# A change to a kernel

A Trainium2 kernel in Tile for eight cores. Each change is traced through the code before it is run; then its result is given, and at the end why.

## The inputs

From the reference program:

~~~python
D_MODEL = 1024
BATCH = 1
SEQ = 2048
DEPTH = 1
CTX_LEN = 256
GRID_W = 64
ROPE_THETA = 10000.0
Q_BLOCK = 128
LN_EPS = 1e-5
RMS_EPS = 1e-6
SUBLN_EPS = 1e-5
MLA_HEADS = 8
MLA_NOPE = 64
MLA_ROPE = 32
MLA_V = 64
MLA_Q_LORA = 384
MLA_KV_LORA = 256
MLA_WIDTH = MLA_HEADS * MLA_V
MLA_SCALE = (MLA_NOPE + MLA_ROPE) ** -0.5
DIFF_HEADS = 4
DIFF_HD = 64
DIFF_WIDTH = DIFF_HEADS * 2 * DIFF_HD
DIFF_SCALE = DIFF_HD ** -0.5
IN_SPLITS = (
    MLA_Q_LORA,
    MLA_KV_LORA,
    MLA_ROPE,
    MLA_WIDTH,
    DIFF_WIDTH,
    DIFF_WIDTH,
    DIFF_WIDTH,
    DIFF_WIDTH,
    2 * D_MODEL,
)
N_IN = sum(IN_SPLITS)
IN_OFFSETS = tuple(int(o) for o in np.cumsum(IN_SPLITS)[:-1])
ALPHA = (2 * DEPTH) ** 0.25
BETA = (8 * DEPTH) ** -0.25
kernel_name = "hybrid_mla_diffattn_dit_layer"
_drawn_inputs = setup_float32
def setup_float32(seed: int = 0) -> dict:
    key = jax.random.key(0)
    ks = jax.random.split(key, 20)
    nrm = lambda k, shape, s: jax.random.normal(k, shape, jnp.float32) * s
    L, D = DEPTH, D_MODEL
    return {
        "x": nrm(ks[0], (BATCH, SEQ, D), 1.0),
        "c": nrm(ks[1], (BATCH, D), 1.0),
        "ctx": nrm(ks[2], (BATCH, CTX_LEN, D), 1.0),
        "c_ctx": nrm(ks[3], (D,), 1.0),
        "w_mod": nrm(ks[4], (L, D, 3 * D), 0.5 * D ** -0.5),
        "b_mod": nrm(ks[5], (L, 3 * D), 0.01),
        "w_in": nrm(ks[6], (L, D, N_IN), D ** -0.5),
        "mla_q_norm": 1.0 + nrm(ks[7], (L, MLA_Q_LORA), 0.01),
        "mla_kv_norm": 1.0 + nrm(ks[8], (L, MLA_KV_LORA), 0.01),
        "w_uq": nrm(ks[9], (L, MLA_Q_LORA, MLA_HEADS * (MLA_NOPE + MLA_ROPE)), MLA_Q_LORA ** -0.5),
        "w_ukv": nrm(ks[10], (L, MLA_KV_LORA, MLA_HEADS * (MLA_NOPE + MLA_V)), MLA_KV_LORA ** -0.5),
        "diff_lambda": nrm(ks[11], (L, 4, DIFF_HD), 0.1),
        "diff_subln": 1.0 + nrm(ks[12], (L, 2 * DIFF_HD), 0.01),
        "w_oa": nrm(ks[13], (L, MLA_WIDTH, D), BETA * MLA_WIDTH ** -0.5),
        "w_ob": nrm(ks[14], (L, DIFF_WIDTH, D), BETA * DIFF_WIDTH ** -0.5),
        "w_out": nrm(ks[15], (L, D, D), BETA * D ** -0.5),
        "ln_g": 1.0 + nrm(ks[16], (L, D), 0.01),
        "ln_b": nrm(ks[17], (L, D), 0.01),
    }
def setup_float32(seed=0):
    import zlib
    import numpy as np
    out = dict(_drawn_inputs(seed))
    spreads = {}
    factors = {'ctx': 8.0,
     'c_ctx': 8.0,
     'b_mod': 8.0,
     'mla_q_norm': 8.0,
     'mla_kv_norm': 8.0,
     'w_uq': 8.0,
     'w_ukv': 6.794,
     'diff_lambda': 8.0,
     'diff_subln': 64.0,
     'w_oa': 6.748,
     'ln_g': 31.871,
     'ln_b': 32.84,
     'w_ob': 3.148}
    for name, (base, spread) in spreads.items():
        noise = np.random.default_rng([zlib.crc32(name.encode()), seed]).standard_normal(out[name].shape)
        drawn = base * np.exp(spread * noise) if base else spread * noise
        out[name] = __import__('jax').numpy.asarray(drawn.astype(out[name].dtype))
    for name, factor in factors.items():
        out[name] = (out[name] * factor).astype(out[name].dtype)
    return out
def setup_inputs():
    return {k: jnp.asarray(v).astype(jnp.bfloat16) for k, v in setup_float32(0).items()}
~~~

## The kernel

This version passes the check below. Parts that the changes do not touch are left out, as marked.

~~~python
import numpy as np
from contextlib import ExitStack
from concourse import mybir
import concourse.bass as bass
from concourse.kernels.custom_comms.mesh import tile_mesh_allgather_device, tile_mesh_alltoall_device
F32 = mybir.dt.float32
R32 = mybir.dt.float32r
BF = mybir.dt.bfloat16
ACT = mybir.ActivationFunctionType
ALU = mybir.AluOpType
AX = mybir.AxisListType
ALL = ("core_a", "core_b", "hbm")
GROUPS = [list(range(8))]
MLA_SCALE = 96.0 ** -0.5
DIFF_SCALE = 64.0 ** -0.5
ALPHA = 2.0 ** 0.25
def input_shard_spec():
    return {
        "x": (None, ALL, None),
        "w_mod": (None, None, ALL),
        "b_mod": (None, ALL),
    }
def _rope_rows(d_dim, half, tok):
    inv = 10000.0 ** (-np.arange(half, dtype=np.float64) / half)
    pos = [tok // 64, tok % 64]
    ang = np.zeros((d_dim, len(tok)))
    for d in range(d_dim):
        ang[d] = pos[d // (2 * half)] * inv[d % half]
    return np.cos(ang), np.sin(ang)
def _rope_perm(d_dim, half):
    p = np.zeros((d_dim, d_dim))
    for d in range(d_dim):
        if d % (2 * half) < half:
            p[d + half, d] = -1.0
        else:
            p[d - half, d] = 1.0
    return p
def kernel(tc, ins, outs):
    import ml_dtypes
# ... lines 40 to 43 left out
    for r in range(8):
# ... lines 45 to 47 left out
        td.append(np.tile(np.stack([cd, sd], 1)[:, :, None, :], (2, 1, 2, 1)))
        tq.append(np.tile(np.stack([cq_, sq_], 1), (4, 1, 1)))
# ... lines 50 to 55 left out
    cst_d = nc.inline_tensor(cst.astype(bf16), name="cst_d")
    w_in = ins["w_in"][0].rearrange("(k p) n -> p k n", p=128)
    E = mybir.EngineType
    with ExitStack() as st:
        per = st.enter_context(tc.sbuf_pool(name="per", bufs=1, side="left"))
        wgp = st.enter_context(tc.sbuf_pool(name="wgp", bufs=4, side="left"))
        wk = st.enter_context(tc.sbuf_pool(name="wk", bufs=2, side="left"))
        PE_ = tc.sbuf_pool(name="pe", bufs=1, side="right")
        pe = PE_.__enter__()
        WS = tc.sbuf_pool(name="wsm", bufs=3, side="right")
        wsm = WS.__enter__()
        PA = tc.sbuf_pool(name="pa", bufs=1, side="right")
        pa_ = PA.__enter__()
        PG = tc.psum_pool(name="psg0", bufs=8)
        psg0 = PG.__enter__()
        gen_pool = [psg0]
        MS = tc.manual_schedule(engines={E.PE, E.DVE, E.Activation, E.Pool, E.SP})
        MS.__enter__()
        pid = nc.sync.partition_id()
        pid_pe = nc.tensor.partition_id()
        pid_act = nc.scalar.partition_id()
        def gen(shape, dtype=F32, name="g"):
            return gen_pool[0].tile(shape, dtype, name=name, tag="g")
        def wtile(n, name="wg"):
            return wgp.tile([128, 8, n], BF, name=name, tag="wg")
        def stile(shape, name):
            return wsm.tile(shape, BF, name=name, tag="ws")
        def hold(t, src):
            nc.vector.tensor_copy(t, src)
        cin = per.tile([128, 2, 8], BF, name="cin")
        nc.sync.dma_start(out=cin[:, 0, :], in_=ins["c"][0].rearrange("(p k) -> p k", k=8))
        nc.sync.dma_start(out=cin[:, 1, :], in_=ins["c_ctx"].rearrange("(p k) -> p k", k=8))
        bm = per.tile([1, 384], BF, name="bm")
        nc.sync.dma_start(out=bm[:], in_=ins["b_mod"][0:1, :])
        wm = stile([128, 8, 384], "wm")
        nc.sync.dma_start(out=wm[:], in_=ins["w_mod"][0].rearrange("(p k) n -> p k n", k=8))
        xo = per.tile([128, 2, 1024], BF, name="xo")
        nc.sync.dma_start(out=xo[:], in_=ins["x"][0].rearrange("(i p) d -> p i d", p=128))
        cstb = per.tile([128, 3, 128], BF, name="cstb")
        nc.sync.dma_start(out=cstb[:], in_=cst_d[:, :, :])
        idb, prd = cstb[:, 0, :], cstb[:, 1, :]
        co = pa_.tile([128, 2, 1024], BF, name="co")
        nc.sync.dma_start(out=co[:], in_=ins["ctx"][0].rearrange("(i p) d -> p i d", p=128))
        QTd = per.tile([128, 2048], BF, name="QTd")
        KTd = per.tile([128, 2304], BF, name="KTd")
        Vd = per.tile([128, 18, 129], BF, name="Vd")
        QT = per.tile([97, 2048], R32, name="QT")
        KT = per.tile([97, 2304], R32, name="KT")
        Vm = per.tile([128, 18, 65], BF, name="Vm")
        onf = pe.tile([128, 768], F32, name="onf")
        nc.gpsimd.memset(onf[:], 1.0)
        one4 = per.tile([1, 2, 2], BF, name="one4")
        nc.vector.memset(one4[:], 0.0)
        nc.vector.memset(one4[:, :, 0:1], 1.0)
        onesb = per.tile([128, 128], BF, name="onesb")
        nc.vector.memset(onesb[:], 1.0)
        nc.vector.memset(Vd[:, 0:2, 128:129], 1.0)
        nc.vector.memset(Vm[:, 0:2, 64:65], 1.0)
        nc.vector.memset(QTd[64:128, :], 0.0)
        nc.vector.memset(KTd[64:128, :], 1.0)
        ones = pe.tile([128, 2], R32, name="ones")
        nc.vector.tensor_copy(ones[:], onf[:, 0:2])
        th = per.tile([128, 2, 8], F32, name="th")
        nc.scalar.activation(th[:], cin[:], ACT.Tanh, scale=0.5)
        s2 = per.tile([128, 2, 8], F32, name="s2")
        nc.vector.scalar_tensor_tensor(s2[:], th[:], 1.0, cin[:], op0=ALU.add, op1=ALU.mult)
        nc.vector.tensor_scalar(s2[:], s2[:], 0.5, None, op0=ALU.mult)
        sc = per.tile([128, 8, 2, 2], BF, name="sc")
        nc.vector.tensor_copy(sc[:, :, :, 0], s2[:].rearrange("p v k -> p k v"))
        nc.vector.tensor_tensor(sc[:, :, :, 1], s2[:].rearrange("p v k -> p k v"), sc[:, :, :, 0], op=ALU.subtract)
        for j in range(3):
            nc.vector.tensor_copy(KT[96:97, j * 768:(j + 1) * 768], onf[96:97, :])
        pm = gen([128, 3, 2, 2])
        for j in range(3):
# ... lines 130 to 132 left out
        m6 = per.tile([128, 3, 2], F32, name="m6")
        nc.vector.tensor_reduce(m6[:], pm[:], axis=AX.X, op=ALU.add)
        mod8 = per.tile([128, 8, 6], F32, name="mod8")
        tile_mesh_allgather_device(tc, mod8[:], m6[:].rearrange("p j v -> p (j v)"), "R p f -> S p R f", replica_groups=GROUPS)
        src = m6[0:1, 0, 0:1]
        qnb = pe.tile([128, 5], BF, name="qnb")
        wc1 = stile([128, 8, 288], "wc1")
        wc2 = stile([128, 8, 384], "wc2")
        tabd = pe.tile([128, 2, 2, 256], BF, name="tabd")
        tabq = pe.tile([128, 2, 256], F32, name="tabq")
# ... lines 143 to 156 left out
        idf = per.tile([128, 128], F32, name="idf")
        nc.vector.tensor_copy(idf[:], idb)
        prq = pe.tile([128, 128], R32, name="prq")
        nc.vector.tensor_copy(prq[:], cstb[:, 2, :])
        xT = pa_.tile([128, 2, 8, 128], BF, name="xT")
        cT = pa_.tile([128, 2, 8, 128], BF, name="cT")
# ... lines 163 to 172 left out
        mod = per.tile([128, 24, 2], F32, name="mod")
        nc.vector.tensor_copy(mod[:].rearrange("p b v -> p (b v)"), mod8[:].rearrange("p r s -> p (r s)"))
        nc.vector.tensor_scalar(mod[:, 8:16, :], mod[:, 8:16, :], 1.0, None, op0=ALU.add)
        wcR = pa_.tile([128, 8, 672], R32, name="wcR")
        hr = pa_.tile([128, 8, 512], R32, name="hr")
        hball = per.tile([128, 8, 512], BF, name="hball")
# ... lines 179 to 185 left out
        craw = pa_.tile([128, 2, 512], F32, name="craw")
# ... lines 187 to 193 left out
        for t in range(2):
            csq = wk.tile([128, 512], R32, name="csq", tag="w1")
# ... lines 196 to 198 left out
        kraw = pa_.tile([128, 256], R32, name="kraw")
# ... lines 200 to 204 left out
        qn = pe.tile([128, 5], F32, name="qn")
        nc.vector.tensor_copy(qn[:], qnb[:])
        cqR = pe.tile([128, 3, 256], R32, name="cqR")
        csqq = []
        for t in range(3):
# ... lines 210 to 212 left out
            csq = wk.tile([128, 256], R32, name="csq", tag=("w2", "w2", "w3")[t])
# ... lines 214 to 224 left out
        ka = pa_.tile([128, 256], F32, name="ka")
        kb = pa_.tile([128, 256], F32, name="kb")
        krs = pe.tile([128, 256], R32, name="krs")
        def rsqrt(dst, src, n, eps, t):
            I32 = mybir.dt.int32
            x = src
            if n is not None:
                nc.vector.tensor_scalar(t[1], src, 1.0 / n, eps, op0=ALU.mult, op1=ALU.add)
                x = t[1]
            nc.vector.tensor_scalar(dst.bitcast(I32), x.bitcast(I32), 1, None, op0=ALU.logical_shift_right)
            nc.vector.tensor_scalar(dst.bitcast(I32), dst.bitcast(I32), -1, 0x5F3759DF, op0=ALU.mult, op1=ALU.add)
            for _ in range(3):
                nc.vector.scalar_tensor_tensor(t[0], dst, -0.5, x, op0=ALU.mult, op1=ALU.mult)
                nc.vector.tensor_tensor(t[0], t[0], dst, op=ALU.mult)
                nc.vector.scalar_tensor_tensor(dst, t[0], 1.5, dst, op0=ALU.add, op1=ALU.mult)
        sK = pe.tile([64, 8, 256], BF, name="sK")
        sQ = pe.tile([64, 8, 256], BF, name="sQ")
        sV = pe.tile([128, 8, 2, 129], BF, name="sV")
        sMV = pe.tile([128, 8, 2, 65], BF, name="sMV")
        nc.gpsimd.memset(sV[:, :, :, 128:129], 1.0)
        nc.gpsimd.memset(sMV[:, :, :, 64:65], 1.0)
        def qk_mm(w, jj):
            pq_ = gen([128, 2, 256])
            for b in range(2):
                j = 2 * jj + b
                for k in range(8):
                    nc.tensor.matmul(pq_[:, b, :], w[:, k, j * 128:(j + 1) * 128], hball[:, k, 256:512], start=(k == 0), stop=(k == 7))
            qk = wk.tile([128, 2, 256], BF, name="qk", tag="w1")
            nc.scalar.copy(qk[:], pq_[:])
            t1 = wk.tile([128, 2, 256], BF, name="t1", tag="w2")
            nc.vector.tensor_tensor(t1[:], qk[:], tabd[:, 0], op=ALU.mult)
            return qk, t1, jj
        def qk_rope(st_, dst):
            qk, t1, jj = st_
            pr = gen([128, 2, 256])
            nc.tensor.matmul(pr[:], prd, qk[:], start=True, stop=True)
            t2 = wk.tile([128, 2, 256], BF, name="t2", tag="w3")
            nc.vector.tensor_tensor(t2[:], pr[:], tabd[:, 1], op=ALU.mult)
            for o in range(2):
                nc.vector.tensor_tensor(dst[:, 4 * jj + o:4 * jj + o + 3:2, :], t1[64 * o:64 * o + 64], t2[64 * o:64 * o + 64], op=ALU.add)
# ... lines 265 to 268 left out
        rc6 = pe.tile([128, 3, 6], F32, name="rc6")
# ... lines 270 to 275 left out
        for i in range(6):
            dg = pa_.tile([128, 128], F32, name=f"dgr{i}")
# ... lines 278 to 285 left out
        ckv = pe.tile([128, 2, 512], R32, name="ckv")
        for t in range(2):
            nc.vector.scalar_tensor_tensor(ckv[:, t, :], craw[:, t, :], qn[:, 3 + t:4 + t], rkv[:], op0=ALU.mult, op1=ALU.mult)
        rq = pe.tile([128, 256], F32, name="rq")
# ... lines 290 to 296 left out
        PS = tc.sbuf_pool(name="ps", bufs=1, side="right")
        ps_ = PS.__enter__()
        sMK = ps_.tile([64, 8, 256], R32, name="sMK")
        sMQ = ps_.tile([96, 8, 256], R32, name="sMQ")
        wcr = ps_.tile([128, 2, 128], R32, name="wcr")
        nc.scalar.copy(wcr[:], wukv[:, :, bass.ds(pid_act, 1), :].rearrange("p k o n -> p k (o n)"))
        wuqR = ps_.tile([128, 3, 768], R32, name="wuqR")
        wukvR = ps_.tile([128, 2, 1024], R32, name="wukvR")
# ... lines 305 to 309 left out
        for k in range(3):
            nc.gpsimd.tensor_copy(wuqR[:, k, 0:256].rearrange("p (h n) -> p h n", h=8), wuq[:, k, :, 64:96])
            nc.gpsimd.tensor_copy(wuqR[:, k, 256:768].rearrange("p (h n) -> p h n", h=8), wuq[:, k, :, 0:64])
        def v_mm(t):
            pv = gen([128, 4, 128])
            for k in range(8):
                nc.tensor.matmul(pv[:].rearrange("p a b -> p (a b)"), hball[:, k, 256 + t * 128:384 + t * 128], wdv[:, k, :], start=(k == 0), stop=(k == 7))
            nc.scalar.copy(sV[:, 0::2, t, 0:128], pv[:])
            nc.vector.tensor_copy(sV[:, 1::2, t, 0:128], pv[:])
        v_mm(0)
        qk_rope(b1, sQ)
        v_mm(1)
        def exchange(pairs):
            with tc.collective(replica_groups=GROUPS, shared_outs=[o for o, _ in pairs], sems=len(pairs)) as cc:
                for (o, i), sem in zip(pairs, cc.sems):
                    if len(i.shape) == 3:
                        cc.remote_dma_broadcast_einops(o, i, remote_sem=sem, rearrange="R p S f -> S p R f")
                    else:
                        cc.remote_dma_broadcast_einops(o, i, remote_sem=sem, repeat="R p f -> S p R f")
                for (o, _), sem in zip(pairs, cc.sems):
                    cc.wait_inc(sem, 16, acquire=[o])
# ... lines 331 to 333 left out
        for jj in range(2):
# ... lines 335 to 341 left out
        for t in range(2):
# ... lines 343 to 345 left out
            nc.scalar.copy(sMV[:, :, t, 0:64], pv[:])
        pr_ = gen([128, 2, 256])
        for b in range(2):
            for k in range(3):
                nc.tensor.matmul(pr_[:, b, :], wuqR[:, k, b * 128:(b + 1) * 128], cqR[:, k, :], start=(k == 0), stop=(k == 2))
        qraw = wk.tile([128, 2, 256], R32, name="qraw", tag="w1")
        nc.scalar.copy(qraw[:], pr_[:])
        rqt = ps_.tile([128, 2, 2, 256], F32, name="rqt")
# ... lines 354 to 356 left out
        ta = wk.tile([128, 2, 256], F32, name="ta", tag="w2")
        nc.vector.tensor_tensor(ta[:], qraw[:], rqt[:, 0], op=ALU.mult)
        pns = []
        for jj in range(2):
            pn = gen([128, 2, 256])
            for b in range(2):
                j = 2 * jj + b
                for k in range(3):
                    nc.tensor.matmul(pn[:, b, :], wuqR[:, k, 256 + j * 128:384 + j * 128], cqR[:, k, :], start=(k == 0), stop=(k == 2))
            pns.append(pn)
        prt = gen([128, 2, 256])
        nc.tensor.matmul(prt[:], prq[:], qraw[:], start=True, stop=True)
        for jj in range(2):
            for b in range(2):
                for o in range(2):
                    nc.vector.tensor_tensor(sMQ[0:64, 2 * (2 * jj + b) + o, :], pns[jj][64 * o:64 * o + 64, b, :], rq[64 * o:64 * o + 64], op=ALU.mult)
        tb = wk.tile([128, 2, 256], F32, name="tb", tag="w3")
        nc.vector.tensor_tensor(tb[:], prt[:], rqt[:, 1], op=ALU.mult)
        for hh in range(4):
            nc.vector.tensor_tensor(sMQ[64:96, hh:hh + 5:4, :], ta[32 * hh:32 * hh + 32], tb[32 * hh:32 * hh + 32], op=ALU.add)
        exchange([(KT[64:96, 256:2304].rearrange("d (r i) -> d r i", r=8), krs[64:96]),
                  (KT[0:64, 256:2304].rearrange("d (r i) -> d r i", r=8), sMK[:]),
                  (Vm[:, 2:18, :].rearrange("p (r t) d -> p r (t d)", r=8), sMV[:].rearrange("p h t d -> p h (t d)")),
                  (QT[0:96, :].rearrange("d (r i) -> d r i", r=8), sMQ[:])])
        pkc = gen([64, 256])
        for k in range(8):
            nc.tensor.matmul(pkc[:], wdk[:, k, bass.ds(pid_pe * 64, 64)], hball[:, k, 0:256], start=(k == 0), stop=(k == 7))
        nc.scalar.copy(KTd[0:64, 0:256], pkc[:])
        pv = gen([128, 2, 128])
        for i in range(2):
            for k in range(8):
                nc.tensor.matmul(pv[:, i, :], hball[:, k, i * 128:(i + 1) * 128], wdv[:, k, bass.ds((pid_pe // 2) * 128, 128)], start=(k == 0), stop=(k == 7))
        nc.scalar.copy(Vd[:, 0:2, 0:128], pv[:])
        pkn = gen([128, 256])
        for k in range(2):
            nc.tensor.matmul(pkn[:], wcr[:, k, :], ckv[:, k, 0:256], start=(k == 0), stop=(k == 1))
        nc.scalar.copy(KT[0:64, 0:256], pkn[0:64, :])
        pvm = gen([128, 2, 64])
        for i in range(2):
            for k in range(2):
                nc.tensor.matmul(pvm[:, i, :], ckv[:, k, i * 128:(i + 1) * 128], wcr[:, k, 64:128], start=(k == 0), stop=(k == 1))
        nc.scalar.copy(Vm[:, 0:2, 0:64], pvm[:])
        MS.__exit__(None, None, None)
        wgs = {}
        def gate_load(b):
            base = (672, 2720, 3232, 3744, 4256, 4768)[b]
            wgs[b] = wtile(512)
            hold(wgs[b][0:1, 0, 0:1], sV[0:1, 7, 1, 0:1] if b == 0 else wgs[b - 1][0:1, 7, 511:512])
            nc.sync.dma_start(out=wgs[b][:], in_=w_in[:, :, base:base + 512])
        gate_load(0)
        PS.__exit__(None, None, None)
        WS.__exit__(None, None, None)
        PE_.__exit__(None, None, None)
        PG.__exit__(None, None, None)
        p2 = st.enter_context(tc.sbuf_pool(name="p2", bufs=1, side="left"))
        pp = st.enter_context(tc.sbuf_pool(name="pp", bufs=3, side="left"))
        pst = st.enter_context(tc.psum_pool(name="pst", bufs=2))
        psa = st.enter_context(tc.psum_pool(name="psa", bufs=2))
        psg = st.enter_context(tc.psum_pool(name="psg", bufs=2))
        gen_pool[0] = psg
        gT = p2.tile([128, 8, 256], BF, name="gT")
        thT = p2.tile([128, 16, 256], BF, name="thT")
        def gate_unit(b, jj):
            pg = gen([128, 2, 256])
            for i in range(2):
                j = 2 * jj + i
                for k in range(8):
                    nc.tensor.matmul(pg[:, i, :], wgs[b][:, k, j * 128:(j + 1) * 128], hball[:, k, 256:512], start=(k == 0), stop=(k == 7))
            j0 = b * 4 + 2 * jj
            if b < 2:
                tg = wk.tile([128, 2, 256], F32, name="tg", tag="w2")
                nc.scalar.activation(tg[:], pg[:], ACT.Tanh, scale=0.5)
                nc.vector.scalar_tensor_tensor(gT[:, j0:j0 + 2, :], tg[:], 1.0, pg[:], op0=ALU.add, op1=ALU.mult)
            else:
                nc.scalar.activation(thT[:, j0 - 8:j0 - 6, :], pg[:], ACT.Tanh, scale=0.5)
        for b in range(1, 6):
            gate_load(b)
        fo = st.enter_context(tc.sbuf_pool(name="fo", bufs=1, side="right"))
        woab = fo.tile([128, 8, 1024], BF, name="woab")
        wout = fo.tile([128, 8, 1024], BF, name="wout")
        nc.sync.dma_start(out=woab[:, 4:8, :], in_=ins["w_ob"][0].rearrange("(k p) n -> p k n", p=128))
        nc.sync.dma_start(out=woab[:, 0:4, :], in_=ins["w_oa"][0].rearrange("(k p) n -> p k n", p=128))
        nc.sync.dma_start(out=wout[:], in_=ins["w_out"][0].rearrange("(k p) n -> p k n", p=128))
        sub = per.tile([128, 1], F32, name="sub")
        subb = per.tile([128, 1], BF, name="subb")
        nc.sync.dma_start(out=subb[:], in_=ins["diff_subln"][0].rearrange("(p o) -> p o", o=1))
        lng = fo.tile([128, 1024], BF, name="lng")
        lnb = fo.tile([128, 1024], BF, name="lnb")
        nc.sync.dma_start(out=lng[:], in_=ins["ln_g"][0].partition_broadcast(128))
        nc.sync.dma_start(out=lnb[:], in_=ins["ln_b"][0].partition_broadcast(128))
        dl = fo.tile([128, 4, 64], BF, name="dl")
        nc.sync.dma_start(out=dl[:].rearrange("p a b -> p (a b)"), in_=ins["diff_lambda"][0].rearrange("a b -> (a b)").partition_broadcast(128))
        nlam = per.tile([128, 1], F32, name="nlam")
        gbc = fo.tile([128, 1024], BF, name="gbc")
        def prep_lam():
            nc.vector.tensor_scalar(sub[:], subb[:], 0.5 * (1.0 - (0.8 - 0.6)), None, op0=ALU.mult)
            lp = fo.tile([128, 2, 64], F32, name="lp")
            nc.vector.tensor_tensor(lp[:], dl[:, 0::2, :], dl[:, 1::2, :], op=ALU.mult)
            ls = fo.tile([128, 2], F32, name="ls")
            nc.vector.tensor_reduce(ls[:], lp[:], axis=AX.X, op=ALU.add)
            le = fo.tile([128, 2], F32, name="le")
            nc.scalar.activation(le[:], ls[:], ACT.Exp)
            nc.vector.tensor_tensor(nlam[:], le[:, 1:2], le[:, 0:1], op=ALU.subtract)
            nc.vector.tensor_scalar(nlam[:], nlam[:], -(0.8 - 0.6), None, op0=ALU.add)
        def prep_wob(k):
            nc.vector.tensor_scalar(woab[:, 4 + k, :], woab[:, 4 + k, :], sub[:], None, op0=ALU.mult)
        def prep_gate(h):
            pgb = gen([128, 4, 128])
            for j in range(4):
                dg = wk.tile([128, 128], BF, name="dg")
                nc.vector.tensor_scalar(dg[:], idb, mod[:, 16 + h * 4 + j, 0:1], 0.5, op0=ALU.mult, op1=ALU.mult)
                nc.tensor.matmul(pgb[:, j, :], onesb[:], dg[:], start=True, stop=True)
            nc.vector.tensor_copy(gbc[:, h * 512:(h + 1) * 512], pgb[:].rearrange("p a b -> p (a b)"))
        def prep_wout(k):
            nc.vector.tensor_tensor(wout[:, k, :], wout[:, k, :], gbc[:], op=ALU.mult)
        def chunk(Q, rows, c):
            return Q[0:rows, :].rearrange("d (r p i) -> d p r i", r=8, p=2)[:, c // 2, 4 * (c % 2):4 * (c % 2) + 4, :]
        HD = dict(Q=QTd, K=KTd, mr=64, sr=128, V=Vd, dv=128, scale=DIFF_SCALE)
        HM = dict(Q=QT, K=KT, mr=96, sr=97, V=Vm, dv=64, scale=MLA_SCALE)
        nmt = {}
        def max_unit(H, c, qt):
            key = (H["dv"], c)
            if key not in nmt:
                nmt[key] = wk.tile([128, 4], F32, name="nm")
            nm = nmt[key]
            mx = wk.tile([128, 5], F32, name="mx")
            q0 = (4 * (c % 2) + qt) * 256 + (c // 2) * 128
            for g in range(5):
                n = 512 if g < 4 else 256
                pm_ = gen([128, 512])
                nc.tensor.matmul(pm_[:, 0:n], H["Q"][0:H["mr"], q0:q0 + 128], H["K"][0:H["mr"], g * 512:g * 512 + n], start=True, stop=True)
                nc.vector.tensor_reduce(mx[:, g:g + 1], pm_[:, 0:n], axis=AX.X, op=ALU.max)
            nc.vector.tensor_reduce(nm[:, qt:qt + 1], mx[:], axis=AX.X, op=ALU.max, negate=True)
        def max_end(H, c):
            nm = nmt[(H["dv"], c)]
            ptm = gen([1, 4, 128])
            for qt in range(4):
                nc.tensor.transpose(ptm[:, qt, :], nm[:, qt:qt + 1], idf[:])
            r = H["mr"]
            nc.vector.tensor_copy(chunk(H["Q"], r + 1, c)[r:r + 1], ptm[:])
        oD = [p2.tile([128, 8, 128], BF, name=f"oD{p}") for p in range(2)]
        oM = [p2.tile([128, 8, 64], BF, name=f"oM{p}") for p in range(2)]
        rD = [p2.tile([128, 8, 128], BF, name=f"rD{p}") for p in range(2)]
        rM = [p2.tile([128, 8, 64], BF, name=f"rM{p}") for p in range(2)]
        fs = {}
        def norm_d(p):
            od = fo.tile([128, 4, 128], F32, name="od")
            nc.vector.scalar_tensor_tensor(od[:], rD[p][:, 1::2, :], nlam[:], rD[p][:, 0::2, :], op0=ALU.mult, op1=ALU.add)
            sq = fo.tile([128, 4, 128], F32, name="sq")
            nc.vector.tensor_tensor(sq[:], od[:], od[:], op=ALU.mult)
            ms = fo.tile([128, 4], F32, name="ms")
            nc.vector.tensor_reduce(ms[:], sq[:], axis=AX.X, op=ALU.add)
            mt = fo.tile([128, 3, 4], F32, name="mt")
            rsqrt(mt[:, 2], ms[:], 128.0, 1e-5, (mt[:, 0], mt[:, 1]))
            odn = fo.tile([128, 4, 128], BF, name=f"odn{p}")
            for h in range(4):
                nc.vector.tensor_scalar(odn[:, h, :], od[:, h, :], mt[:, 2, h:h + 1], None, op0=ALU.mult)
            fs["odn", p] = odn
        def trans(p, m):
            if m == 0:
                fs["oT", p] = fo.tile([128, 8, 128], BF, name=f"oT{p}")
            oT = fs["oT", p]
            ptt = gen([128, 4, 128], BF)
            lo = 4 - 4 * m
            for t in range(4):
                src = fs["odn", p][:, t, :] if m == 0 else rM[p][:, 2 * t:2 * t + 2, :].rearrange("p a b -> p (a b)")
                nc.tensor.transpose(ptt[:, t, :], src, idb)
            nc.vector.tensor_tensor(oT[:, lo:lo + 4, :], ptt[:], gT[:, lo:lo + 4, p * 128:(p + 1) * 128], op=ALU.mult)
        def branch(p, m, h):
            if (m, h) == (0, 0):
                fs["ub", p] = fo.tile([128, 8, 128], BF, name=f"ub{p}")
                fs["uT", p] = fo.tile([128, 8, 128], BF, name=f"uT{p}")
            oT, ub, uT = fs["oT", p], fs["ub", p], fs["uT", p]
            lo = 4 - 4 * m
            pa = gen([128, 4, 128])
            for j in range(4):
                dc = (h * 4 + j) * 128
                for k in range(4):
                    nc.tensor.matmul(pa[:, j, :], woab[:, lo + k, dc:dc + 128], oT[:, lo + k, :], start=(k == 0), stop=(k == 3))
            hs = slice(h * 4, h * 4 + 4)
            if m == 0:
                nc.vector.scalar_tensor_tensor(ub[:, hs, :], thT[:, 8 + h * 4:12 + h * 4, p * 128:(p + 1) * 128], 1.0, pa[:], op0=ALU.add, op1=ALU.mult)
            else:
                ua = fo.tile([128, 4, 128], BF, name="ua")
                nc.vector.scalar_tensor_tensor(ua[:], thT[:, hs, p * 128:(p + 1) * 128], 1.0, pa[:], op0=ALU.add, op1=ALU.mult)
                nc.vector.tensor_tensor(uT[:, hs, :], ua[:], ub[:, hs, :], op=ALU.add)
        og = fo.tile([128, 8, 1024], BF, name="og")
        def zhalf(p, h):
            if h == 0:
                fs["z"] = fo.tile([128, 1024], F32, name="z")
                fs["zs"] = fo.tile([128, 12], F32, name="zs")
            z, zs, uT = fs["z"], fs["zs"], fs["uT", p]
            zq = fo.tile([128, 512], BF, name="zq")
            pz = gen([128, 512])
            for j in range(8):
                nc.tensor.matmul(pz[:], uT[:, j, :], wout[:, j, h * 512:(h + 1) * 512], start=(j == 0), stop=(j == 7))
            nc.vector.scalar_tensor_tensor(z[:, h * 512:(h + 1) * 512], xo[:, p, h * 512:(h + 1) * 512], ALPHA, pz[:], op0=ALU.mult, op1=ALU.add, accum_out=zs[:, h:h + 1])
            nc.scalar.activation(zq[:], z[:, h * 512:(h + 1) * 512], ACT.Square, accum_out=zs[:, 2 + h:3 + h])
        def lnorm(p):
            z, zs = fs["z"], fs["zs"]
            nc.vector.tensor_tensor(zs[:, 4:5], zs[:, 0:1], zs[:, 1:2], op=ALU.add)
            nc.vector.tensor_scalar(zs[:, 4:5], zs[:, 4:5], 1.0 / 1024, None, op0=ALU.mult)
            nc.vector.tensor_tensor(zs[:, 5:6], zs[:, 2:3], zs[:, 3:4], op=ALU.add)
            nc.vector.tensor_tensor(zs[:, 6:7], zs[:, 4:5], zs[:, 4:5], op=ALU.mult)
            nc.vector.scalar_tensor_tensor(zs[:, 7:8], zs[:, 5:6], 1.0 / 1024, zs[:, 6:7], op0=ALU.mult, op1=ALU.subtract)
            rsqrt(zs[:, 8:9], zs[:, 7:8], 1.0, 1e-5, (zs[:, 9:10], zs[:, 10:11]))
            zn = fo.tile([128, 1024], BF, name="zn")
            nc.vector.tensor_scalar(zn[:], z[:], zs[:, 4:5], zs[:, 8:9], op0=ALU.subtract, op1=ALU.mult)
            nc.vector.tensor_tensor(zn[:], zn[:], lng[:], op=ALU.mult)
            nc.vector.tensor_tensor(zn[:], zn[:], lnb[:], op=ALU.add)
            tile_mesh_allgather_device(tc, og[:], zn[:], "R p f -> S p R f", replica_groups=GROUPS)
            nc.sync.dma_start(out=out[0].rearrange("(r a i) d -> a i r d", r=8, a=2)[p], in_=og[:])
        chunks = [(HD, c) for c in range(4)] + [(HM, c) for c in range(4)]
        U = lambda f, *a: (lambda: f(*a))
        fill = [[] for _ in range(8)]
        for n in range(8):
            if n < 7:
                H, c = chunks[n + 1]
                fill[n] += [U(max_unit, H, c, qt) for qt in range(4)] + [U(max_end, H, c)]
        for i, (b, jj) in enumerate([(b, jj) for b in range(1, 6) for jj in range(2)]):
            fill[(0, 0, 1, 1, 2, 2, 3, 3, 4, 4)[i]].append(U(gate_unit, b, jj))
        fill[2] += [prep_lam] + [U(prep_wob, k) for k in range(4)]
        fill[4] += [U(norm_d, 0), U(prep_gate, 0), U(prep_gate, 1)] + [U(prep_wout, k) for k in range(8)]
        fill[5] += [U(norm_d, 1)]
        fill[5] += [U(trans, p, 0) for p in range(2)] + [U(branch, p, 0, h) for p in range(2) for h in range(2)]
        fill[7] += [U(trans, 0, 1), U(branch, 0, 1, 0), U(branch, 0, 1, 1), U(zhalf, 0, 0), U(zhalf, 0, 1), U(lnorm, 0)]
        groups = [(n, g) for n in range(8) for g in range(9)]
        pts = {}
        pos = {}
        def s_group(i):
            n, g = groups[i]
            H, c = chunks[n]
            ps = pst.tile([128, 2, 4, 128], F32, name="ps")
            for j in range(2):
                kt = 2 * g + j
                nc.tensor.matmul(ps[:, j], H["K"][0:H["sr"], kt * 128:(kt + 1) * 128], chunk(H["Q"], H["sr"], c), start=True, stop=True)
            pts[i] = pp.tile([128, 2, 4, 128], BF, name="pt")
            nc.scalar.activation(pts[i][:], ps[:], ACT.Exp, scale=H["scale"])
        def pv_group(i):
            n, g = groups[i]
            H, c = chunks[n]
            dv = H["dv"]
            per_bank = 4 if dv == 64 else 2
            if g == 0:
                pos[n] = [psa.tile([128, per_bank, dv + 1], F32, name="po") for _ in range(4 // per_bank)]
            pt = pts.pop(i)
            for j in range(2):
                kt = 2 * g + j
                for qt in range(4):
                    nc.tensor.matmul(pos[n][qt // per_bank][:, qt % per_bank, :], pt[:, j, qt, :], H["V"][:, kt, :],
                                     start=(kt == 0 and qt % per_bank == 0), stop=(kt == 17), skip_group_check=True)
            if g < 8:
                return
            rc = wk.tile([128, 4], F32, name="rc")
            for bk in range(4 // per_bank):
                nc.vector.reciprocal(rc[:, bk * per_bank:(bk + 1) * per_bank], pos[n][bk][:, :, dv])
            for qt in range(4):
                po = pos[n][qt // per_bank][:, qt % per_bank, 0:dv]
                r = 4 * (c % 2) + qt
                if dv == 128:
                    nc.vector.tensor_scalar(oD[c // 2][:, r, :], po, rc[:, qt:qt + 1], None, op0=ALU.mult)
                else:
                    nc.vector.tensor_scalar(oM[c // 2][:, r, :], po, rc[:, qt:qt + 1], 0.5, op0=ALU.mult, op1=ALU.mult)
            if c % 2 == 1:
                o, r = (oD, rD) if dv == 128 else (oM, rM)
                tile_mesh_alltoall_device(tc, r[c // 2][:], o[c // 2][:], replica_groups=GROUPS)
        gate_unit(0, 0)
        for qt in range(4):
            max_unit(HD, 0, qt)
        max_end(HD, 0)
        gate_unit(0, 1)
        s_group(0)
        for i, (n, g) in enumerate(groups):
            if i + 1 < len(groups):
                s_group(i + 1)
            u = fill[n]
            for f in u[len(u) * g // 8:len(u) * (g + 1) // 8]:
                f()
            pv_group(i)
        trans(1, 1)
        for h in range(2):
            branch(1, 1, h)
        for h in range(2):
            zhalf(1, h)
        lnorm(1)
~~~

## The check

Each version is built for the chip and then run in the instruction-level simulator with its race detector on. The run must end, and the outputs must be finite and agree with the reference within bounds. A version can fail by a data race, a semaphore race, a deadlock, NaN or inf, wrong values, a read of memory that it has not written, or a refusal by the build. The simulator fills memory that was never written with NaN and refuses most reads of bytes that still belong to an earlier tile. Tile gives a tile its slot at its first write; tiles of one tag take their slots in the order in which the code first writes them, while other ready work may be reordered; a deadlock over slots is found when the kernel is built. The race detector takes semaphore waits and drains, with what follows from them, as order. Queue order serves between TensorE's matmuls and transposes, except in the row-tile case below; on another engine it does not order a compute instruction's write after an earlier compute instruction's read, whatever the distance. It also counts as data races, when nothing orders them, two engines on one PSUM bank and 32-partition quadrant, reads included; two matmuls from different row tiles of one tiling mode into one bank and quadrant; and two Pool instructions in which different Q7 cores both read or both write the same 16 partitions, the cores being counted from each operand's start partition. A wait on an engine's compute instruction covers its earlier compute instructions. Most reads of SBUF or PSUM bytes last written under another tensor's name are refused, padding included.

## Change 1, to the kernel above

~~~diff
--- before.py
+++ after.py
@@ -69,8 +69,7 @@
         PG = tc.psum_pool(name="psg0", bufs=8)
         psg0 = PG.__enter__()
         gen_pool = [psg0]
-        MS = tc.manual_schedule(engines={E.PE, E.DVE, E.Activation, E.Pool, E.SP})
-        MS.__enter__()
+        st.enter_context(tc.manual_schedule(engines={E.PE, E.DVE, E.Activation, E.Pool, E.SP}))
         pid = nc.sync.partition_id()
         pid_pe = nc.tensor.partition_id()
         pid_act = nc.scalar.partition_id()
@@ -396,13 +395,15 @@
             for k in range(2):
                 nc.tensor.matmul(pvm[:, i, :], ckv[:, k, i * 128:(i + 1) * 128], wcr[:, k, 64:128], start=(k == 0), stop=(k == 1))
         nc.scalar.copy(Vm[:, 0:2, 0:64], pvm[:])
-        MS.__exit__(None, None, None)
         wgs = {}
+        scr = per.tile([1, 16], BF, name="scr")
+        def after(i, src):
+            nc.sync.dma_start(out=scr[0:1, i:i + 1], in_=src)
         def gate_load(b):
             base = (672, 2720, 3232, 3744, 4256, 4768)[b]
             wgs[b] = wtile(512)
-            hold(wgs[b][0:1, 0, 0:1], sV[0:1, 7, 1, 0:1] if b == 0 else wgs[b - 1][0:1, 7, 511:512])
             nc.sync.dma_start(out=wgs[b][:], in_=w_in[:, :, base:base + 512])
+        after(0, sV[0:1, 7, 1, 0:1])
         gate_load(0)
         PS.__exit__(None, None, None)
         WS.__exit__(None, None, None)
@@ -429,14 +430,24 @@
                 nc.vector.scalar_tensor_tensor(gT[:, j0:j0 + 2, :], tg[:], 1.0, pg[:], op0=ALU.add, op1=ALU.mult)
             else:
                 nc.scalar.activation(thT[:, j0 - 8:j0 - 6, :], pg[:], ACT.Tanh, scale=0.5)
-        for b in range(1, 6):
-            gate_load(b)
         fo = st.enter_context(tc.sbuf_pool(name="fo", bufs=1, side="right"))
         woab = fo.tile([128, 8, 1024], BF, name="woab")
         wout = fo.tile([128, 8, 1024], BF, name="wout")
+        for b in range(1, 4):
+            after(b, wgs[b - 1][0:1, 7, 511:512])
+            gate_load(b)
+        after(4, wgs[3][0:1, 7, 511:512])
         nc.sync.dma_start(out=woab[:, 4:8, :], in_=ins["w_ob"][0].rearrange("(k p) n -> p k n", p=128))
+        after(5, woab[0:1, 7, 1023:1024])
+        gate_load(4)
+        after(6, wgs[4][0:1, 7, 511:512])
         nc.sync.dma_start(out=woab[:, 0:4, :], in_=ins["w_oa"][0].rearrange("(k p) n -> p k n", p=128))
-        nc.sync.dma_start(out=wout[:], in_=ins["w_out"][0].rearrange("(k p) n -> p k n", p=128))
+        after(7, woab[0:1, 3, 1023:1024])
+        gate_load(5)
+        after(8, wgs[5][0:1, 7, 511:512])
+        for i in range(2):
+            nc.sync.dma_start(out=wout[:, 4 * i:4 * i + 4, :], in_=ins["w_out"][0].rearrange("(k p) n -> p k n", p=128)[:, 4 * i:4 * i + 4, :])
+            after(9 + i, wout[0:1, 4 * i + 3, 1023:1024])
         sub = per.tile([128, 1], F32, name="sub")
         subb = per.tile([128, 1], BF, name="subb")
         nc.sync.dma_start(out=subb[:], in_=ins["diff_subln"][0].rearrange("(p o) -> p o", o=1))
@@ -471,15 +482,13 @@
             nc.vector.tensor_tensor(wout[:, k, :], wout[:, k, :], gbc[:], op=ALU.mult)
         def chunk(Q, rows, c):
             return Q[0:rows, :].rearrange("d (r p i) -> d p r i", r=8, p=2)[:, c // 2, 4 * (c % 2):4 * (c % 2) + 4, :]
-        HD = dict(Q=QTd, K=KTd, mr=64, sr=128, V=Vd, dv=128, scale=DIFF_SCALE)
-        HM = dict(Q=QT, K=KT, mr=96, sr=97, V=Vm, dv=64, scale=MLA_SCALE)
-        nmt = {}
-        def max_unit(H, c, qt):
-            key = (H["dv"], c)
-            if key not in nmt:
-                nmt[key] = wk.tile([128, 4], F32, name="nm")
-            nm = nmt[key]
-            mx = wk.tile([128, 5], F32, name="mx")
+        HD = dict(i=0, Q=QTd, K=KTd, mr=64, sr=128, V=Vd, dv=128, scale=DIFF_SCALE)
+        HM = dict(i=1, Q=QT, K=KT, mr=96, sr=97, V=Vm, dv=64, scale=MLA_SCALE)
+        nmax = p2.tile([128, 2, 4, 4], F32, name="nmax")
+        xmax = p2.tile([128, 5], F32, name="xmax")
+        rcp = p2.tile([128, 4], F32, name="rcp")
+        def max_full(H, c, qt):
+            nm, mx = nmax[:, H["i"], c], xmax
             q0 = (4 * (c % 2) + qt) * 256 + (c // 2) * 128
             for g in range(5):
                 n = 512 if g < 4 else 256
@@ -487,8 +496,14 @@
                 nc.tensor.matmul(pm_[:, 0:n], H["Q"][0:H["mr"], q0:q0 + 128], H["K"][0:H["mr"], g * 512:g * 512 + n], start=True, stop=True)
                 nc.vector.tensor_reduce(mx[:, g:g + 1], pm_[:, 0:n], axis=AX.X, op=ALU.max)
             nc.vector.tensor_reduce(nm[:, qt:qt + 1], mx[:], axis=AX.X, op=ALU.max, negate=True)
+        def max_ctx(H, c, u):
+            pm_ = gen([128, 2, 256])
+            for i in range(2):
+                q0 = (4 * (c % 2) + 2 * u + i) * 256 + (c // 2) * 128
+                nc.tensor.matmul(pm_[:, i, :], H["Q"][0:H["mr"], q0:q0 + 128], H["K"][0:H["mr"], 0:256], start=True, stop=True)
+            nc.vector.tensor_reduce(nmax[:, H["i"], c, 2 * u:2 * u + 2], pm_[:], axis=AX.X, op=ALU.max, negate=True)
         def max_end(H, c):
-            nm = nmt[(H["dv"], c)]
+            nm = nmax[:, H["i"], c]
             ptm = gen([1, 4, 128])
             for qt in range(4):
                 nc.tensor.transpose(ptm[:, qt, :], nm[:, qt:qt + 1], idf[:])
@@ -567,72 +582,124 @@
             tile_mesh_allgather_device(tc, og[:], zn[:], "R p f -> S p R f", replica_groups=GROUPS)
             nc.sync.dma_start(out=out[0].rearrange("(r a i) d -> a i r d", r=8, a=2)[p], in_=og[:])
         chunks = [(HD, c) for c in range(4)] + [(HM, c) for c in range(4)]
-        U = lambda f, *a: (lambda: f(*a))
-        fill = [[] for _ in range(8)]
-        for n in range(8):
-            if n < 7:
-                H, c = chunks[n + 1]
-                fill[n] += [U(max_unit, H, c, qt) for qt in range(4)] + [U(max_end, H, c)]
-        for i, (b, jj) in enumerate([(b, jj) for b in range(1, 6) for jj in range(2)]):
-            fill[(0, 0, 1, 1, 2, 2, 3, 3, 4, 4)[i]].append(U(gate_unit, b, jj))
-        fill[2] += [prep_lam] + [U(prep_wob, k) for k in range(4)]
-        fill[4] += [U(norm_d, 0), U(prep_gate, 0), U(prep_gate, 1)] + [U(prep_wout, k) for k in range(8)]
-        fill[5] += [U(norm_d, 1)]
-        fill[5] += [U(trans, p, 0) for p in range(2)] + [U(branch, p, 0, h) for p in range(2) for h in range(2)]
-        fill[7] += [U(trans, 0, 1), U(branch, 0, 1, 0), U(branch, 0, 1, 1), U(zhalf, 0, 0), U(zhalf, 0, 1), U(lnorm, 0)]
+        ptr = p2.tile([128, 2, 2, 128], BF, name="ptr")
+        okf = p2.tile([128, 4, 4], BF, name="okf")
         groups = [(n, g) for n in range(8) for g in range(9)]
         pts = {}
         pos = {}
-        def s_group(i):
-            n, g = groups[i]
-            H, c = chunks[n]
+        def scores(H, c, g):
             ps = pst.tile([128, 2, 4, 128], F32, name="ps")
             for j in range(2):
                 kt = 2 * g + j
                 nc.tensor.matmul(ps[:, j], H["K"][0:H["sr"], kt * 128:(kt + 1) * 128], chunk(H["Q"], H["sr"], c), start=True, stop=True)
-            pts[i] = pp.tile([128, 2, 4, 128], BF, name="pt")
-            nc.scalar.activation(pts[i][:], ps[:], ACT.Exp, scale=H["scale"])
+            pt = pp.tile([128, 2, 4, 128], BF, name="pt")
+            nc.scalar.activation(pt[:], ps[:], ACT.Exp, scale=H["scale"])
+            return pt
+        def accumulate(H, po, pt, g):
+            per_bank = 4 // len(po)
+            for j in range(2):
+                kt = 2 * g + j
+                for qt in range(4):
+                    nc.tensor.matmul(po[qt // per_bank][:, qt % per_bank, :], pt[:, j, qt, :], H["V"][:, kt, :],
+                                     start=(kt == 0 and qt % per_bank == 0), stop=(kt == 17), skip_group_check=True)
+        def finish(H, c, po, qts=range(4), rc=None):
+            dv, per_bank = H["dv"], len(qts) // len(po)
+            rc = wk.tile([128, 4], F32, name="rc") if rc is None else rc
+            for bk in range(len(po)):
+                nc.vector.reciprocal(rc[:, bk * per_bank:(bk + 1) * per_bank], po[bk][:, :, dv])
+            for i, qt in enumerate(qts):
+                o = po[i // per_bank][:, i % per_bank, 0:dv]
+                r = 4 * (c % 2) + qt
+                if dv == 128:
+                    nc.vector.tensor_scalar(oD[c // 2][:, r, :], o, rc[:, i:i + 1], None, op0=ALU.mult)
+                else:
+                    nc.vector.tensor_scalar(oM[c // 2][:, r, :], o, rc[:, i:i + 1], 0.5, op0=ALU.mult, op1=ALU.mult)
+        def s_group(i):
+            n, g = groups[i]
+            H, c = chunks[n]
+            pts[i] = scores(H, c, g)
         def pv_group(i):
             n, g = groups[i]
             H, c = chunks[n]
-            dv = H["dv"]
-            per_bank = 4 if dv == 64 else 2
             if g == 0:
-                pos[n] = [psa.tile([128, per_bank, dv + 1], F32, name="po") for _ in range(4 // per_bank)]
-            pt = pts.pop(i)
-            for j in range(2):
-                kt = 2 * g + j
-                for qt in range(4):
-                    nc.tensor.matmul(pos[n][qt // per_bank][:, qt % per_bank, :], pt[:, j, qt, :], H["V"][:, kt, :],
-                                     start=(kt == 0 and qt % per_bank == 0), stop=(kt == 17), skip_group_check=True)
-            if g < 8:
-                return
-            rc = wk.tile([128, 4], F32, name="rc")
-            for bk in range(4 // per_bank):
-                nc.vector.reciprocal(rc[:, bk * per_bank:(bk + 1) * per_bank], pos[n][bk][:, :, dv])
-            for qt in range(4):
-                po = pos[n][qt // per_bank][:, qt % per_bank, 0:dv]
-                r = 4 * (c % 2) + qt
-                if dv == 128:
-                    nc.vector.tensor_scalar(oD[c // 2][:, r, :], po, rc[:, qt:qt + 1], None, op0=ALU.mult)
-                else:
-                    nc.vector.tensor_scalar(oM[c // 2][:, r, :], po, rc[:, qt:qt + 1], 0.5, op0=ALU.mult, op1=ALU.mult)
-            if c % 2 == 1:
-                o, r = (oD, rD) if dv == 128 else (oM, rM)
-                tile_mesh_alltoall_device(tc, r[c // 2][:], o[c // 2][:], replica_groups=GROUPS)
+                nb = 1 if H["dv"] == 64 else 2
+                pos[n] = [psa.tile([128, 4 // nb, H["dv"] + 1], F32, name="po") for _ in range(nb)]
+            po = pos[n]
+            accumulate(H, po, pts.pop(i), g)
+            if g == 8:
+                finish(H, c, po)
+                if n < 4:
+                    per_bank = 4 // len(po)
+                    for bk in range(len(po)):
+                        nc.vector.tensor_scalar(okf[:, n, bk * per_bank:(bk + 1) * per_bank], po[bk][:, :, H["dv"]], 1e30, None, op0=ALU.is_lt)
+        flg = {}
+        def flag(lo, hi):
+            w = (hi - lo) * 4
+            pf = gen([1, w])
+            nc.tensor.matmul(pf[:], onesb[:, 0:1], okf[:, lo:hi, :].rearrange("p a b -> p (a b)"), start=True, stop=True)
+            fs_ = p2.tile([1, 2], F32, name=f"fs{lo}")
+            nc.vector.tensor_reduce(fs_[:, 0:1], pf[:], axis=AX.X, op=ALU.add)
+            fi = p2.tile([1, 1], mybir.dt.int32, name=f"fi{lo}")
+            nc.vector.tensor_scalar(fi[:], fs_[:, 0:1], 128.0 * w - 0.5, None, op0=ALU.is_lt)
+            flg[lo] = fi
+        def redo(lo, hi):
+            v = nc.values_load(flg[lo][0:1, 0:1], min_val=0, max_val=1)
+            with tc.If(v > 0):
+                for n in range(lo, hi):
+                    H, c = chunks[n]
+                    for qt in range(4):
+                        max_full(H, c, qt)
+                    max_end(H, c)
+                    for hq in range(2):
+                        po = gen([128, 2, H["dv"] + 1])
+                        for g in range(9):
+                            ps = gen([128, 2, 2, 128])
+                            for j in range(2):
+                                kt = 2 * g + j
+                                nc.tensor.matmul(ps[:, j], H["K"][0:H["sr"], kt * 128:(kt + 1) * 128], chunk(H["Q"], H["sr"], c)[:, 2 * hq:2 * hq + 2, :], start=True, stop=True)
+                            nc.scalar.activation(ptr[:], ps[:], ACT.Exp, scale=H["scale"])
+                            for j in range(2):
+                                for i in range(2):
+                                    nc.tensor.matmul(po[:, i, :], ptr[:, j, i, :], H["V"][:, 2 * g + j, :],
+                                                     start=(g + j + i == 0), stop=(g == 8 and j == 1), skip_group_check=True)
+                        finish(H, c, [po], (2 * hq, 2 * hq + 1), rcp)
+        def send(o, r):
+            tile_mesh_alltoall_device(tc, r[:], o[:], replica_groups=GROUPS)
+        U = lambda f, *a: (lambda: f(*a))
+        fill = [[[] for _ in range(9)] for _ in range(8)]
+        def put(n, gs, units):
+            for i, u in enumerate(units):
+                fill[n][gs[len(gs) * i // len(units)]].append(u)
+        for n in range(7):
+            H, c = chunks[n + 1]
+            if n < 3:
+                put(n, [4, 6, 7], [U(max_ctx, H, c, 0), U(max_ctx, H, c, 1), U(max_end, H, c)])
+            else:
+                put(n, [1, 3, 5, 6, 7], [U(max_full, H, c, qt) for qt in range(4)] + [U(max_end, H, c)])
+        put(4, [2], [U(flag, 0, 4)])
+        put(4, [5], [U(redo, 0, 4), U(send, oD[0], rD[0]), U(send, oD[1], rD[1])])
+        put(6, [0], [U(send, oM[0], rM[0])])
+        for i, (b, jj) in enumerate([(b, jj) for b in range(1, 6) for jj in range(2)]):
+            put((0, 0, 1, 1, 2, 2, 3, 3, 4, 4)[i], [(1, 5)[i % 2]], [U(gate_unit, b, jj)])
+        put(2, [1, 2, 3, 4, 5], [prep_lam] + [U(prep_wob, k) for k in range(4)])
+        put(5, [0, 1, 2, 3, 4, 5, 6], [U(prep_gate, 0), U(prep_gate, 1)] + [U(prep_wout, k) for k in range(8)])
+        put(4, [8], [U(norm_d, 0)])
+        put(5, [1], [U(norm_d, 1)])
+        put(5, [0, 1, 2, 3, 5, 8], [U(trans, 0, 0), U(branch, 0, 0, 0), U(branch, 0, 0, 1), U(trans, 1, 0), U(branch, 1, 0, 0), U(branch, 1, 0, 1)])
+        put(7, [0, 1, 2, 3, 5, 6], [U(trans, 0, 1), U(branch, 0, 1, 0), U(branch, 0, 1, 1), U(zhalf, 0, 0), U(zhalf, 0, 1), U(lnorm, 0)])
         gate_unit(0, 0)
-        for qt in range(4):
-            max_unit(HD, 0, qt)
+        max_ctx(HD, 0, 0)
+        max_ctx(HD, 0, 1)
         max_end(HD, 0)
         gate_unit(0, 1)
         s_group(0)
         for i, (n, g) in enumerate(groups):
             if i + 1 < len(groups):
                 s_group(i + 1)
-            u = fill[n]
-            for f in u[len(u) * g // 8:len(u) * (g + 1) // 8]:
+            for f in fill[n][g]:
                 f()
             pv_group(i)
+        send(oM[1], rM[1])
         trans(1, 1)
         for h in range(2):
             branch(1, 1, h)
~~~

### Trace

1. The diff in order.
 - `MS` becomes `st.enter_context(tc.manual_schedule(...))`, so the fixed order covers the whole kernel.
 - `hold` before gate loads goes. `after(i, src)` copies one element into `scr` [1,16] on the SP queue.
 - The loads of `wgs`, `woab` and `wout` are re-sequenced, and `wout` is split in two.
 - `nm` and `mx` leave `wk`. `nmax`, `xmax`, `rcp`, `ptr` and `okf` enter `p2`.
 - `max_ctx` (keys 0:256 only) serves the HD chunks; `max_full` keeps the old form.
 - `scores`, `accumulate` and `finish` refactor the groups. `flag` and `redo` add a value load and a `tc.If`.
 - `send` is separate, and `fill` becomes a per-(n, g) table.

2. Pools under the longer schedule. `PS`, `WS`, `PE_` and `PG` now exit before the schedule ends. `PS` was already opened inside it. On the stack, `p2`, `pp`, `fo` and the PSUM pools close before the schedule, which closes before `wk`, `wgp` and `per`. The nesting is proper.

3. Gate loads: can SP block for ever? `wgp` has 4 slots. `wgs[0]` to `wgs[3]` fill them once earlier weights are released. `gate_load(4)` comes on SP before `gate_unit(0, 0)` in the text, and needs the slot whose last reader is `gate_unit(0, 1)`. That unit runs on PE and needs only `wgs[0]` and `hball`; both precede the block. `gate_load(5)` needs `wgs[1]` free, whose last reader is `gate_unit(1, 1)` at n=0, g=5. Does PE need anything queued on SP behind that load before then? Up to (0,5) PE uses scores, V tiles, `max_ctx` and `wgs[1]`; none is queued behind. `wout`, `subb`, `lng`, `dl` and the exchanges come later: `prep_lam` is at n=2 and the first send at n=4. The wait is one-way between engines, so no cycle forms.

4. `after` sources. `after(0, sV[0:1, 7, 1, 0:1])` reads what `v_mm(1)` wrote, before `PE_` exits. `after(b, wgs[b - 1][0:1, 7, 511:512])` follows that load. `after(5, woab[0:1, 7, ...])` follows the 4:8 load, `after(7, ...)` the 0:4 load, and each `wout` half is read at its own last row. `scr` columns 0 to 10 are each written once and never read.

5. Is `max_ctx` safe? It writes `pm_` [128,2,256], 2 KiB, one bank. Two `start=True` matmuls take disjoint columns; the second clears only bits, which the Trainium skill's PSUM page says leaves data alone, and nothing accumulates. The reduce takes [128,2,256] to `nmax[:, 0, c, 2u:2u+2]`, so u=0 and u=1 fill all four columns before `max_end`. For n<3, `put(n, [4, 6, 7], ...)` gives g=4, 6, 7; the next chunk's scores are issued at the head of g=8. For n=3 to 6 the five units land on 1, 3, 5, 6, 7, also in time.

6. Could the weaker bound overflow? The result stays a ratio of sums, so a shift below the true maximum changes no value unless exp overflows. `c_ctx` is enlarged eightfold, which widens the context modulation and so its keys; the own-token keys come from unit-scale `x` and `c`. Scores carry 1/8. A gap of about 69 in the exponent to reach 1e30 is implausible; if reached, `okf` turns 0 and the redo runs.

7. The flag. `finish` ends each HD chunk, then DVE writes `okf[:, n, 0:2]` and `[2:4]` from `po[bk][:, :, 128]`, for n=0 to 3, the last at (3,8). `flag(0, 4)` at (4,2) multiplies `onesb[:, 0:1]` by 16 columns: 16 sums of 128, total 2048. The test is `< 2047.5`, so `fi` is 0 when all pass. Each byte read has a writer; PE writes PSUM and DVE reads it.

8. `redo` at (4,5). `po` holds one of the two `g` slots, while `ps` tiles come 9 times. Does the second `ps` need the slot of `po`? Slots come from a free pool, so each `ps` takes the slot that the previous one left after its exp. `ptr` is rewritten after the four matmuls that read it. `start=(g + j + i == 0)` fires once; at i=1 the bits are clear, so that matmul overwrites. `finish` gets `qts` of 2 and one bank: `per_bank` 2, rows `4 * (c % 2) + qt`. The max and Q row of HD chunks have no later reader outside.

9. Main-path accumulators. `pst` is 2 tiles of 4 KiB, four banks; `psa` two; `psg` two: eight. For n<4, `nb` is 2 with `per_bank` 2; for HM `nb` is 1 with 4 columns of 65, 1040 bytes. New `po` tiles at g=0 follow the previous `finish` and `okf` reads. `pts` holds at most two of three `pp` slots.

10. Consumers. `send` of both oD halves follows `redo` in the same list at (4,5). `norm_d(0)` is at (4,8), `norm_d(1)` at (5,1), `trans(0,0)` at (5,0), `trans(1,0)` at (5,3). `oM[0]` ends at (5,8), is sent at (6,0) and read at (7,0). `gate_unit(5, 1)` runs at (4,5), before the first branch at n=5. `prep_wout` ends at (5,6), before `zhalf` at n=7. `oM[1]` is sent after the loop, before `trans(1, 1)`.

11. Space, bytes with 32-byte padding, printed tiles: `per` 48544, `wgp` 32768, `wk` 12864, `p2` 25888, `pp` 6144, `fo` 83168: 209376. The SBUF page of the Trainium skill gives about 208 KiB usable. That leaves about 3,500. The change adds 1312 in `p2` and 32 in `per` and drops 128 in `wk`, so 1216 net. Left-out lines may hold small left-side tiles; nothing printed takes the remainder.

12. Weighing. No fault follows from the printed lines. Two accesses carry risk: the `ps` slots beside `po` in `redo`, closed by the free pool, and the SP load of `wgs[4]` ahead of its releasing reader, closed because `gate_unit(0, 1)` needs nothing behind it on SP. The runtime branch inside the fixed schedule remains the least supported part. The forecast is a pass.

Verdict before the run: it passes the check (chance of passing: 73 in 100).

### Result

The version passed the check.

## Why change 1 passed

A near version deadlocked:

~~~text
concourse.bass_interp.DeadlockException: Deadlock detected!
Tile g_844 (needed by I-845, InstMatmult from kernel.py::495) is waiting for a slot of tag 'g' (without tag= or offset=, a tile's tag is its name) of pool 'psg' (bufs=2); all of that tag's slots are held by g_819, g_840.
Tile wg_784 (needed by I-785, InstTensorCopy from kernel.py::83) is waiting for a slot of tag 'wg' (without tag= or offset=, a tile's tag is its name) of pool 'wgp' (bufs=4); all of that tag's slots are held by wg_751, wg_775, wg_778, wg_781.
If the tiles on a line above must be live at the same time, raise bufs= for their tag or give some of them another tag.
[cut]
~~~

From that version to this one (the hunks that bear on the fault; 8 others are left out):

~~~diff
--- before.py
+++ after.py
@@ -397,9 +397,12 @@
         nc.scalar.copy(Vm[:, 0:2, 0:64], pvm[:])
         wgs = {}
+        scr = per.tile([1, 16], BF, name="scr")
+        def after(i, src):
+            nc.sync.dma_start(out=scr[0:1, i:i + 1], in_=src)
         def gate_load(b):
             base = (672, 2720, 3232, 3744, 4256, 4768)[b]
             wgs[b] = wtile(512)
-            hold(wgs[b][0:1, 0, 0:1], sV[0:1, 7, 1, 0:1] if b == 0 else wgs[b - 1][0:1, 7, 511:512])
             nc.sync.dma_start(out=wgs[b][:], in_=w_in[:, :, base:base + 512])
+        after(0, sV[0:1, 7, 1, 0:1])
         gate_load(0)
         PS.__exit__(None, None, None)
@@ -428,12 +431,22 @@
             else:
                 nc.scalar.activation(thT[:, j0 - 8:j0 - 6, :], pg[:], ACT.Tanh, scale=0.5)
-        for b in range(1, 6):
-            gate_load(b)
         fo = st.enter_context(tc.sbuf_pool(name="fo", bufs=1, side="right"))
         woab = fo.tile([128, 8, 1024], BF, name="woab")
         wout = fo.tile([128, 8, 1024], BF, name="wout")
+        for b in range(1, 4):
+            after(b, wgs[b - 1][0:1, 7, 511:512])
+            gate_load(b)
+        after(4, wgs[3][0:1, 7, 511:512])
         nc.sync.dma_start(out=woab[:, 4:8, :], in_=ins["w_ob"][0].rearrange("(k p) n -> p k n", p=128))
+        after(5, woab[0:1, 7, 1023:1024])
+        gate_load(4)
+        after(6, wgs[4][0:1, 7, 511:512])
         nc.sync.dma_start(out=woab[:, 0:4, :], in_=ins["w_oa"][0].rearrange("(k p) n -> p k n", p=128))
-        nc.sync.dma_start(out=wout[:], in_=ins["w_out"][0].rearrange("(k p) n -> p k n", p=128))
+        after(7, woab[0:1, 3, 1023:1024])
+        gate_load(5)
+        after(8, wgs[5][0:1, 7, 511:512])
+        for i in range(2):
+            nc.sync.dma_start(out=wout[:, 4 * i:4 * i + 4, :], in_=ins["w_out"][0].rearrange("(k p) n -> p k n", p=128)[:, 4 * i:4 * i + 4, :])
+            after(9 + i, wout[0:1, 4 * i + 3, 1023:1024])
         sub = per.tile([128, 1], F32, name="sub")
         subb = per.tile([128, 1], BF, name="subb")
~~~

The place most likely to break is the load of `wgs[4]`. `wgp` has four slots, so it waits for `gate_unit(0, 1)`, the last reader of `wgs[0]`, yet it is written before `gate_unit(0, 0)`. With the whole kernel under `manual_schedule`, an instruction waiting for a slot stalls all later work on its engine.

The near version had that first write in `hold`, a `tensor_copy` on DVE. The message names it: `wg_784`, needed by the `InstTensorCopy`. It also shows `g_844`, needed by a matmul on PE, waiting on the two `psg` slots. Tiles and instructions share one numbering in the message, and it fits the `pg` of `gate_unit(0, 0)` for `g_819` and the `pm_` of two successive `max_ctx` calls, two matmuls and a reduce apart, for `g_840` and `g_844`. Both held tiles are released by DVE work queued behind `hold`. PE waited for DVE, and DVE for `gate_unit(0, 1)` behind it on PE.

Now `after(...)` and the loads run on SP, and `hold` is gone from `gate_load`. DVE reaches the reductions, PE reaches `gate_unit(0, 1)`, and SP resumes; nothing PE or DVE needs before that is queued behind SP.

In the kernel before the change, `hold` stood after `MS.__exit__`, where ready work could be reordered. The rule, slot at first write and fixed order under the schedule, comes from the check's text and the code. The build found the cycle, so nothing reached a chip.

The trace in hindsight. Step 3 decided it: the SP wait on `wgs[0]` is one-way. It never tested what the removed `hold` on DVE would have done.

False, step 3: "needs only `wgs[0]` and `hball`". `gate_unit(0, 1)` also needs a slot of tag `g`, and `psg` has two. The earlier holders, `gate_unit(0, 0)`, two `max_ctx` and `max_end`, are freed through DVE.

Too broad, step 2: "The nesting is proper" holds for the pools on the stack. `PE_`, `WS` and `PG` open before the schedule and exit inside it, and the build accepted that.

The counts in steps 5, 7, 9 and 11 recount correctly, 209376 bytes included. Step 6 rests on a guess about score sizes, step 11 on left-out tiles. The pass settles the space and the branch inside the schedule; whether the redo arm ran is not shown.

To carry over. When a fixed engine order is stretched over a region, find each first write that waits for a pool slot, and check that the engine carrying it has no later work that the slot's release depends on, small PSUM pools included.
